# Two-layer modulated mixer network with a dense FFN and routed experts

A Trainium2 kernel in Tile, and a series of changes to it. Each change is traced through the code, then its result is given.

The kernel runs two mixer layers on 512 token columns kept transposed in `self.xT`. Layer 0 is followed by a dense FFN, and layer 1 by a mixture of eight experts on the last 256 tokens. Weights arrive by DMA in "raw" tiles, are split into high and low F32R parts in "whi" and "wlo" tiles, and feed several TensorE passes that add up in one PSUM bank, which ScalarE and VectorE then read. Modulation vectors land in `self.mod[l]`, four columns per chunk `n`, either by matmul (`ada_chunk`) or by products on VectorE and GpSimd (`ada_vec`). In `moe`, `expert` is a generator of 7 `up` and 14 `down` steps, and one two-block expert is interleaved with two small ones. Tracked reads and writes in code order and the slots of each tag order the work.

## The inputs

The reference program's inputs, by name, type and shape:

~~~text
x: float32 [1, 256, 1024]
c: float32 [1, 1024]
ctx: float32 [1, 256, 1024]
c_ctx: float32 [1024]
ada_w: float32 [2, 1024, 6144]
ada_b: float32 [2, 6144]
norm_mix: float32 [2, 1024]
norm_ffn: float32 [2, 1024]
w_in: float32 [2, 1024, 2416]
w_out: float32 [2, 1024, 1024]
ml_gate_b: float32 [2, 16]
ml_out_norm: float32 [2, 256]
mla_q_norm: float32 [2, 192]
mla_w_uq: float32 [2, 192, 384]
mla_kv_norm: float32 [2, 128]
mla_w_ukv: float32 [2, 128, 512]
mla_q_gain: float32 [2, 96]
mla_k_gain: float32 [2, 96]
sw_q_gain: float32 [2, 64]
sw_k_gain: float32 [2, 64]
sw_sink: float32 [2, 4]
lru_conv_w: float32 [2, 4, 256]
lru_conv_b: float32 [2, 256]
lru_wa: float32 [2, 2, 4, 64, 64]
lru_ba: float32 [2, 2, 256]
lru_wx: float32 [2, 2, 4, 64, 64]
lru_bx: float32 [2, 2, 256]
lru_lam: float32 [2, 2, 256]
ffn_w13: float32 [1, 1024, 5632]
ffn_w2: float32 [1, 2816, 1024]
moe_router: float32 [1, 1024, 8]
moe_router_b: float32 [1, 8]
moe_w13: float32 [1, 8, 1024, 7168]
moe_w2: float32 [1, 8, 3584, 1024]
~~~

## The kernel

This version passes the check below. Parts that the changes do not touch are left out, as marked.

~~~python
from contextlib import ExitStack, contextmanager
from itertools import chain
import numpy as np
import concourse.bass as bass
import concourse.tile as tile
from concourse import mybir
F32 = mybir.dt.float32
F32R = mybir.dt.float32r
I32 = mybir.dt.int32
AF = mybir.ActivationFunctionType
OP = mybir.AluOpType
AX = mybir.AxisListType
PSUM = bass.MemoryType.PSUM
D = 1024
KD = 8
NT = 512
CT, LT = slice(0, 256), slice(256, 512)
SEGS = (CT, LT)
EPS = 1e-6
D_FF = 2816
FE = 3584
NE = 8
CONST_COLS = {
# ... lines 24 to 28 left out
OFF, SPAN = {}, {}
# ... lines 30 to 36 left out
NCONST = _o
def shape_constants():
    c = np.zeros((128, NCONST), np.float32)
    def put(name, a):
        _, _, o, w = OFF[name]
        c[:a.shape[0], o:o + w] = a
# ... lines 43 to 77 left out
    put("iota", np.tile(np.arange(320), (128, 1)))
    put("idx8", np.tile(np.arange(8), (128, 1)))
    put("rev8", np.tile(8 - np.arange(8), (128, 1)))
    put("tri8", np.tile((np.arange(8)[None, :] < np.arange(8)[:, None]).reshape(1, 64), (128, 1)))
    return c
class Parts:
    def __init__(self, tiles, n):
        self.tiles, self.n = tiles, n
    def __getitem__(self, ix):
        _, k, *rest = ix
        return self.tiles[k // self.n][(slice(None), k % self.n, *rest)]
class Net:
    def __init__(self, tc, I, out, dbg=None, stage=99):
        self.tc, self.nc, self.I, self.out, self.dbg, self.stage = tc, tc.nc, I, out, dbg or {}, stage
        self.es = ExitStack()
        self.cp = self.es.enter_context(tc.tile_pool(name="const", bufs=1))
        self.cst = {}
        self.n = self.nsplit = self.pool_lo = 0
    @contextmanager
    def psum(self, name, **tags):
        with self.tc.tile_pool(name=name, bufs=1, space=PSUM) as self.ps:
            self.banks = tags
            yield
    def dump(self, name, ap, rows=None):
        if name in self.dbg:
            dst = self.dbg[name]
            self.nc.sync.dma_start(dst, ap)
    def C(self, name):
        g, o, _, w = OFF[name]
        return self.cst[g][:, o:o + w]
    def load_consts(self, group, mk):
        a, b = SPAN[group]
        self.cst[group] = mk("c_" + group, (128, b - a))
        self.nc.scalar.dma_start(self.cst[group], self.I["consts"][:, a:b])
    def bank(self, tag="A"):
        self.n += 1
        if tag not in self.banks:
            tag = next(iter(self.banks))
        return self.ps.tile([128, 512], F32, name=f"bank{tag}{self.n}", tag=tag, bufs=self.banks[tag])
    def load_w(self, shape, name, *parts):
        r = self.wp.tile(shape, F32, name=name, tag="raw", bufs=self.nraw)
        for d, src in parts:
            self.nc.sync.dma_start(d(r), src)
        return r
    def split_w(self, raw, shape, name):
# ... lines 123 to 125 left out
        with self.tc.high_priority(offset=self.ahead):
            for i in range(2):
                src = raw[:, i * n:(i + 1) * n]
                hi = self.wp.tile(sh, F32R, name=name + "h", tag="whi", bufs=self.nhl)
                lo = self.wp.tile(sh, F32R, name=name + "l", tag="wlo", bufs=self.nhl)
# ... lines 131 to 137 left out
    def raw(self, name, shape):
        return self.wp.tile(list(shape), F32, name=name, tag="raw", bufs=self.nraw)
    def weights(self, shape, name, src):
        with self.tc.high_priority(offset=self.ahead):
            r = self.load_w(shape, name, (lambda t: t, src))
        return self.split_w(r, shape, name)
    def setup(self):
        nc, cp, I = self.nc, self.cp, self.I
        self.load_consts("base", lambda n, s: cp.tile(list(s), F32, name=n))
        self.ident = self.C("ident")
        p1 = self.T2("p1", shape=(128, 128))
        p2 = self.T2("p2", shape=(128, 128))
        nc.gpsimd.memset(p2, 1.0)
        rr = lambda a: a.rearrange("(r p) -> r p", p=128)
        q = nc.scalar
        q.dma_start(p2[0:8], I["c"].rearrange("o (r p) -> (o r) p", p=128))
        q.dma_start(p2[8:16], rr(I["c_ctx"]))
        for l in range(2):
            o = l * 64
            q.dma_start(p1[o:o + 8], rr(I["norm_mix"][l]))
            q.dma_start(p1[o + 8:o + 16], rr(I["norm_ffn"][l]))
            q.dma_start(p1[o + 16:o + 64], rr(I["ada_b"][l]))
        f = lambda a: a.flatten_outer_dims()
        g = nc.gpsimd
        g.dma_start(p2[16:32], I["lru_conv_w"].rearrange("l j (c p) -> (l j c) p", p=128))
        g.dma_start(p2[32:36], I["lru_conv_b"].rearrange("l (c p) -> (l c) p", p=128))
        g.dma_start(p2[36:44], I["lru_ba"].rearrange("l d (c p) -> (l d c) p", p=128))
        g.dma_start(p2[44:52], I["lru_bx"].rearrange("l d (c p) -> (l d c) p", p=128))
        g.dma_start(p2[52:60], I["lru_lam"].rearrange("l d (c p) -> (l d c) p", p=128))
        g.dma_start(p2[60:64], I["ml_out_norm"].rearrange("l (c p) -> (l c) p", p=128))
        g.dma_start(p2[64:66], I["mla_kv_norm"])
        g.dma_start(p2[66:68], I["mla_q_norm"][:, 0:128])
        g.dma_start(p2[68:70, 0:64], I["mla_q_norm"][:, 128:192])
        g.dma_start(p2[70:72, 0:64], I["mla_q_gain"][:, 0:64])
        g.dma_start(p2[72:74, 0:64], I["mla_k_gain"][:, 0:64])
        g.dma_start(p2[74:76, 96:112], I["ml_gate_b"])
        self.pc1 = cp.tile([128, 128], F32, name="pc1")
        self.pc2 = cp.tile([128, 128], F32, name="pc2")
        for src, dst in ((p2, self.pc2), (p1, self.pc1)):
            b = self.bank()
            nc.tensor.transpose(b[:, 0:128], src, self.ident)
            nc.vector.tensor_copy(dst, b[:, 0:128])
        self.eps = cp.tile([128, 1], F32, name="eps")
        nc.vector.memset(self.eps, EPS)
        self.rowp = cp.tile([128, 2, 196], F32, name="rowp")
        o = 0
        for n, a, w in (("sw_q_gain", 0, 64), ("sw_k_gain", 0, 64), ("mla_q_gain", 64, 32), ("mla_k_gain", 64, 32),
                        ("sw_sink", 0, 4)):
            s = I[n][:, a:a + w]
            g.dma_start(self.rowp[:, :, o:o + w],
                        bass.AP(tensor=s.tensor, offset=s.offset, ap=[[0, 128], [s.shape[1] if a == 0 and w in (64, 4) else 96, 2], [1, w]]))
            o += w
        sl = cp.tile([128, 16], F32, name="sl")
        c16 = self.pc2[:, 0:16]
        nc.scalar.activation(sl, c16, AF.Exp, scale=-1.0)
        nc.vector.tensor_scalar(sl, sl, 1.0, None, op0=OP.add)
        nc.vector.reciprocal(sl, sl)
        nc.vector.tensor_tensor(sl, sl, c16, op=OP.mult)
        self.stat = cp.tile([128, 8, 4], F32R, name="stat")
        slv = sl.rearrange("p (s k) -> p k s", s=2)
        nc.scalar.activation(self.stat[:, :, 0:2], slv, AF.Copy)
        nc.vector.tensor_tensor(self.stat[:, :, 2:4], slv, self.stat[:, :, 0:2].bitcast(F32), op=OP.subtract)
        self.sl = sl
        self.mod = [cp.tile([128, 48, 2], F32, name=f"mod{l}") for l in range(2)]
        self.amod = {}
    def load_x(self):
        nc, cp = self.nc, self.cp
        self.xT = [cp.tile([128, NT], F32, name=f"xT{k}") for k in range(KD)]
        srcs = [self.I["ctx"], self.I["x"]]
        raws = []
        for s in range(2):
            raws.append(self.load_w([128, 2, D], f"xin{s}", (lambda t: t, srcs[s].rearrange("o (t p) d -> p (o t) d", p=128))))
        for k in range(KD):
            b = self.bank()
            for t in range(4):
                nc.tensor.transpose(b[:, t * 128:(t + 1) * 128], raws[t // 2][:, t % 2, k * 128:(k + 1) * 128], self.ident)
            if k % 2:
                nc.scalar.activation(self.xT[k], b, AF.Copy)
            else:
                nc.vector.tensor_copy(self.xT[k], b)
    def ada_src(self, l, n, u):
        return self.I["ada_w"][l, u * 512:(u + 1) * 512, n * 512:(n + 1) * 512].rearrange("(k p) c -> p k c", p=128)
    def ada_bias(self, l, n):
        o = l * 64 + 16 + 4 * n
        return self.pc1[:, o:o + 4].unsqueeze(2)
    def ada_chunk(self, l, n):
        nc = self.nc
        b = self.bank()
        for u in range(2):
            hi, lo = self.weights([128, 4, 512], "ada", self.ada_src(l, n, u))
            for k in range(4):
                for i, w in enumerate((hi, lo)):
                    nc.tensor.matmul(b[0:4], lhsT=self.stat[:, u * 4 + k, :], rhs=w[:, k, :],
                                     start=(u == 0 and k == 0 and i == 0), stop=(u == 1 and k == 3 and i == 1))
        row = self.wp.tile([4, 512], F32, name="adarow", tag="adat", bufs=1)
        nc.scalar.activation(row, b[0:4], AF.Copy)
        b2 = self.bank()
        for j in range(4):
            nc.tensor.matmul(b2[:, 2 * j:2 * j + 2], lhsT=row[:, j * 128:(j + 1) * 128],
                             rhs=self.C("sel4")[0:4], start=True, stop=True)
        nc.vector.tensor_tensor(self.mod[l][:, 4 * n:4 * n + 4, :], b2[:, 0:8].rearrange("p (j s) -> p j s", s=2),
                                self.ada_bias(l, n).to_broadcast([128, 4, 2]), op=OP.add)
    def ada_vec(self, l, n, mk, segs=(0, 1), pool_segs=()):
        nc = self.nc
        acc = mk("adaacc", (128, 2, 512))
        for u in range(2):
            r = mk("adav", (128, 4, 512))
            nc.sync.dma_start(r, self.ada_src(l, n, u))
            for k in range(4):
                for m in segs:
                    sc = self.sl[:, 8 * m + 4 * u + k:8 * m + 4 * u + k + 1]
                    a = acc[:, m]
                    first = u == 0 and k == 0
                    if m in pool_segs:
                        t = a
                        if not first:
                            t = mk("adat", (128, 512))
                        nc.gpsimd.tensor_scalar(t, r[:, k], sc, 1.0, op0=OP.mult, op1=OP.mult)
                        if not first:
                            nc.gpsimd.tensor_tensor(a, a, t, op=OP.add)
                    elif first:
                        nc.vector.tensor_scalar(a, r[:, k], sc, None, op0=OP.mult)
                    else:
                        nc.vector.scalar_tensor_tensor(a, r[:, k], sc, a, op0=OP.mult, op1=OP.add)
        m0, ns = segs[0], len(segs)
        with self.tc.high_priority():
            b = self.bank("C")
            for j in range(4):
                for m in segs:
                    nc.tensor.matmul(b[:, 2 * j + m:2 * j + m + 1], lhsT=acc[:, m, j * 128:(j + 1) * 128],
                                     rhs=self.C("ones")[:, 0:1], start=True, stop=True)
            nc.vector.tensor_tensor(self.mod[l][:, 4 * n:4 * n + 4, m0:m0 + ns],
                                    b[:, 0:8].rearrange("p (j s) -> p j s", s=2)[:, :, m0:m0 + ns],
                                    self.ada_bias(l, n).to_broadcast([128, 4, ns]), op=OP.add)
            if l == 1 and n >= 10:
                b = self.bank("C")
                nc.tensor.matmul(b, lhsT=self.C("ones"), rhs=acc[:, 0], start=True, stop=True)
                s = self.g2row[:, (n - 10) * 512:(n - 9) * 512]
                nc.vector.tensor_tensor(s, b, s, op=OP.add)
    def scale_mod(self, l, which, ns=2):
        a = self.cp.tile([128, 8, 2], F32, name=f"am{l}{which}")
        o = 8 + 24 * which
        g = self.pc1[:, l * 64 + 8 * which:l * 64 + 8 * which + 8].unsqueeze(2).to_broadcast([128, 8, ns])
        self.nc.vector.scalar_tensor_tensor(a[:, :, 0:ns], self.mod[l][:, o:o + 8, 0:ns], 1.0, g, op0=OP.add, op1=OP.mult)
        self.amod[l, which] = a
    def make_h(self, l, which, mk, segs=(0, 1)):
        nc = self.nc
        c0, c1 = (0 if 0 in segs else 256), 512
        w = c1 - c0
        t0 = c0 // 128
        acc = mk("sqa", F32)
        for k in range(KD):
            sq = acc if k == 0 else mk("sq", F32)
            nc.scalar.activation(sq[:, :w], self.xT[k][:, c0:c1], AF.Square)
            if k:
                (nc.gpsimd if k < KD - 1 else nc.vector).tensor_tensor(acc[:, :w], acc[:, :w], sq[:, :w], op=OP.add)
        b = self.bank()
        for t in range(w // 128):
            nc.tensor.matmul(b[:, t:t + 1], lhsT=acc[:, t * 128:(t + 1) * 128], rhs=self.C("ones")[:, 0:1], start=True, stop=True)
        rc = self.sm(f"rc{l}{which}", (128, 4))
        self.rstd(rc[:, t0:], b[:, 0:4 - t0], D)
        rs = self.bank()
        dg = mk("dgr", F32)
        for t in range(t0, 4):
            nc.vector.tensor_scalar(dg[:, t * 128:(t + 1) * 128], self.ident, rc[:, t:t + 1], None, op0=OP.mult)
        nc.tensor.matmul(rs[:, c0:], lhsT=self.C("ones"), rhs=dg[:, c0:], start=True, stop=True)
        a = self.amod[l, which]
        sh = 24 * which
        hh, hl = [], []
        for k in range(KD):
            h = mk(f"hh{k}", F32R)
            lo = mk(f"hl{k}", F32R)
            hA = mk("hA", F32)
            for s in segs:
                m = 1 - s
                c = SEGS[s]
                nc.vector.scalar_tensor_tensor(hA[:, c], self.xT[k][:, c], a[:, k, m:m + 1], rs[:, c], op0=OP.mult, op1=OP.mult)
                shc = self.mod[l][:, sh + k, m:m + 1]
                nc.scalar.activation(h[:, c], hA[:, c], AF.Identity, bias=shc)
                nc.vector.scalar_tensor_tensor(lo[:, c], hA[:, c], shc, h[:, c].bitcast(F32), op0=OP.add, op1=OP.subtract)
            hh.append(h)
            hl.append(lo)
        return hh, hl
    def mm3(self, out, whi, wlo, hhi, hlo, start, stop):
        t = self.nc.tensor
        t.matmul(out, lhsT=whi, rhs=hhi, start=start, stop=False)
        t.matmul(out, lhsT=whi, rhs=hlo, start=False, stop=False)
        t.matmul(out, lhsT=wlo, rhs=hhi, start=False, stop=stop)
    N2, N6 = 31, 7
    def T2(self, name, dt=F32, shape=(128, NT)):
        return self.mp.tile(list(shape), dt, name=name, tag="t2", bufs=self.N2)
    def T6(self, name, shape):
        return self.mp.tile(list(shape), F32, name=name, tag="t6", bufs=self.N6)
    def win_unit(self, l, segs, name):
        W = sum(w for _, _, w in segs)
        with self.tc.high_priority(offset=self.ahead):
            r = self.load_w([128, 8, W], name,
                            *[(lambda t, o=o, w=w: t[:, :, o:o + w],
                               self.I["w_in"][l, :, c:c + w].rearrange("(k p) c -> p k c", p=128)) for o, c, w in segs])
        return self.split_w(r, [128, 8, W], name)
    def proj_T(self, w, a, b, c0=0):
        hi, lo = w
        bk = self.bank()
        for k in range(KD):
            self.mm3(bk[0:b - a, c0:], hi[:, k, a:b], lo[:, k, a:b], self.hh[k][:, c0:], self.hl[k][:, c0:],
                     k == 0, k == KD - 1)
        return bk
    def proj_N(self, w, t, W):
        hi, lo = w
        bk = self.bank()
        T = self.nc.tensor
        s = slice(t * 128, (t + 1) * 128)
        for k in range(KD):
            T.matmul(bk[:, :W], lhsT=self.hh[k][:, s], rhs=hi[:, k, :], start=(k == 0), stop=False)
            T.matmul(bk[:, :W], lhsT=self.hh[k][:, s], rhs=lo[:, k, :], start=False, stop=False)
            T.matmul(bk[:, :W], lhsT=self.hl[k][:, s], rhs=hi[:, k, :], start=False, stop=(k == KD - 1))
        return bk
    def emit_y(self, i, y, c0):
        nc, mp = self.nc, self.mp
        hi = self.T2(f"yh{i}", F32R)
        lo = self.T2(f"yl{i}", F32R)
        nc.scalar.activation(hi[:, c0:], y[:, c0:], AF.Copy)
        nc.vector.tensor_tensor(lo[:, c0:], y[:, c0:], hi[:, c0:].bitcast(F32), op=OP.subtract)
        self.yh[i], self.yl[i] = hi, lo
    def rstd(self, out, ss, dim):
        V = self.nc.vector
        n = ss.shape[-1]
        x, u = (self.mp.tile([128, n], F32, name=f"nw{i}", tag=f"nw{i}", bufs=2) for i in range(2))
        yi = self.mp.tile([128, n], I32, name="nwi", tag="nwi", bufs=2)
# ... lines 367 to 374 left out
    def tables(self, l):
# ... lines 376 to 379 left out
        sw = mp.tile([128, 192], F32, name="gsw")
# ... lines 381 to 385 left out
        self.tab = mp.tile([128, 2, 4, 192], F32, name="tab")
# ... lines 387 to 390 left out
    def mlstm_gates(self, l, gs):
# ... lines 392 to 399 left out
        V = nc.vector
# ... lines 401 to 405 left out
        def scan(dst, d0, d1, init, op0, op1):
            V.tensor_tensor_scan(dst[0:32], d0(0, None), d1(0, None), init, op0=op0, op1=op1)
            r = dst[32:64]
            V.tensor_tensor_scan(r[:, CT][:, ::-1], d0(1, CT), d1(1, CT), init, op0=op0, op1=op1)
            V.tensor_tensor_scan(r[:, LT][:, ::-1], d0(1, LT), d1(1, LT), r[:, 0:1], op0=op0, op1=op1)
        def view(t):
            return lambda d, s: t[0:32] if d == 0 else t[32:64, s][:, ::-1]
# ... lines 413 to 422 left out
        self.acol = mp.tile([128, 4, 64], F32, name="acol")
        self.emcol = mp.tile([128, 4, 64], F32, name="emcol")
# ... lines 425 to 427 left out
    def mlstm(self, l, full):
        nc, mp = self.nc, self.mp
        V = nc.vector
# ... lines 431 to 437 left out
        for h in range(4):
            hp = slice(64 * (h % 2), 64 * (h % 2) + 64)
            E = [self.T6(f"E{d}", (128, nsl, 128)) for d in range(2)]
# ... lines 441 to 488 left out
            for d in range(2):
# ... lines 490 to 497 left out
                den = mp.tile([128, nt], F32, name="den", tag="den", bufs=4)
# ... lines 499 to 504 left out
                else:
                    tmp = mp.tile([128, nt, 64], F32, name="htmp", tag="htmp", bufs=2)
# ... lines 507 to 511 left out
        ss = mp.tile([128, nt * 4], F32, name="hss")
# ... lines 513 to 525 left out
    def attend(self, i0, full, heads, sink=None):
        nc, mp = self.nc, self.mp
        V = nc.vector
# ... lines 529 to 531 left out
        for t in tt:
            nk = 2 if t < 2 else 4
            w = nk * 128
            sm = mp.tile([128, 4], F32, name="sm", tag="sm", bufs=4)
            ob = self.bank("B")
            nm = mp.tile([128, 4], F32, name="nm", tag="nm", bufs=4)
            for h, (qT, kT, vv, oc) in enumerate(heads):
# ... lines 539 to 550 left out
                P = self.T2("P")
# ... lines 552 to 555 left out
                PT = self.T2("PT")
# ... lines 557 to 563 left out
            if sink is not None:
                es = mp.tile([128, 4], F32, name="es", tag="es", bufs=2)
# ... lines 566 to 584 left out
    def rope(self, dst, x, parts, t0, nf, tmp):
        nc = self.nc
        nt, nh, w = x.shape[1:]
        pr = lambda a: a.rearrange("p t h (a s f) -> p (t h a) s f", s=2, f=nf)
        nc.scalar.activation(pr(tmp), pr(x)[:, :, ::-1, :], AF.Copy)
        for a, z, o in parts:
            tb = lambda i: self.tab[:, i, t0:t0 + nt, o:o + w].unsqueeze(2).to_broadcast([128, nt, z - a, w])
            nc.gpsimd.tensor_tensor(tmp[:, :, a:z], tmp[:, :, a:z], tb(1), op=OP.mult)
            nc.vector.tensor_tensor(x[:, :, a:z], x[:, :, a:z], tb(0), op=OP.mult)
        nc.vector.tensor_tensor(dst, x, tmp, op=OP.add)
    def mla(self, l, full):
        nc, mp = self.nc, self.mp
        V = nc.vector
# ... lines 598 to 603 left out
        Q = self.T6("Q", (128, nq, 4, 96))
        K = self.T6("K", (128, 4, 4, 96))
# ... lines 606 to 620 left out
        kr = mp.tile([128, 4, 1, 32], F32, name="kr")
        V.tensor_copy(kr.rearrange("p t h c -> p (t h c)"), bk[:, 0:128])
        n1, n2 = 16, nq * 4
        ss = mp.tile([128, n1 + 2 * n2 + 4], F32, name="mss")
# ... lines 625 to 633 left out
        sq = mp.tile([128, 4, 32], F32, name="krsq")
# ... lines 635 to 638 left out
        def bc(a, z, w):
            return ss[:, a:z].unsqueeze(2).to_broadcast([128, z - a, w])
# ... lines 641 to 647 left out
        self.rope(kr, kr, ((0, 1, 160),), 0, 8, mp.tile([128, 4, 1, 32], F32, name="krt"))
        nc.gpsimd.tensor_copy(K[:, :, :, 64:96], kr.to_broadcast([128, 4, 4, 32]))
        gq = mp.tile([96, 1], F32, name="gq")
# ... lines 651 to 665 left out
    def swa(self, l, full):
        nc, mp = self.nc, self.mp
        V = nc.vector
        t0 = 0 if full else 2
        X = self.swx
# ... lines 671 to 673 left out
        ss = mp.tile([128, 24], F32, name="xss")
# ... lines 675 to 695 left out
    def lru_params(self, l):
# ... lines 697 to 705 left out
        t = mp.tile([128, 4], F32, name="lamt")
        self.nsp = mp.tile([128, 8], F32, name="nsp")
# ... lines 708 to 714 left out
    def lru_gates(self, l):
        nc, mp = self.nc, self.mp
        V = nc.vector
# ... lines 718 to 739 left out
    def lru_scan(self, l):
        nc, mp = self.nc, self.mp
        V = nc.vector
# ... lines 743 to 766 left out
    def lru_out(self, full):
        nc = self.nc
        c0 = 0 if full else 256
        cs = slice(c0, NT)
        for c in range(2):
            h = self.hsc[c, 0]
            nc.gpsimd.tensor_tensor(h[:, cs], h[:, cs], self.hsc[c, 1][:, cs], op=OP.add)
            nc.vector.tensor_tensor(h[:, cs], self.gg[c][:, cs], h[:, cs], op=OP.mult)
    def mixer(self, l, full):
        nc, mp = self.nc, self.mp
        A = nc.scalar.activation
        V = nc.vector
# ... lines 779 to 782 left out
        T = self.T2
# ... lines 784 to 853 left out
        b = self.bank("B")
        one = self.C("ones")[:, 0:1]
        for t in range(4):
            s = slice(t * 128, (t + 1) * 128)
            if t >= t0:
                nc.tensor.matmul(b[:, t:t + 1], lhsT=sa[:, s], rhs=one, start=True, stop=False)
                nc.tensor.matmul(b[:, t:t + 1], lhsT=sb[0:64, s], rhs=one[0:64], start=False, stop=True)
            nc.tensor.matmul(b[:, 4 + t:5 + t], lhsT=sc[:, s], rhs=one, start=True, stop=True)
        rs = self.mla_rs = mp.tile([128, 8], F32, name="mrs")
        self.rstd(rs[:, t0:4], b[:, t0:4], 192)
# ... lines 864 to 881 left out
    def w_out(self, l, full):
        nc = self.nc
        q0 = 0 if full else 256
        for u in range(4):
            hi, lo = self.weights([128, 8, 256], "wo", self.I["w_out"][l, :, u * 256:(u + 1) * 256].rearrange("(k p) c -> p k c", p=128))
            for j in range(2):
                m = 2 * u + j
                b = self.bank()
                for k in range(KD):
                    s = slice(j * 128, j * 128 + 128)
                    self.mm3(b[:, q0:], hi[:, k, s], lo[:, k, s], self.yh[k][:, q0:], self.yl[k][:, q0:], k == 0, k == KD - 1)
                for sg in ((0, 1) if full else (1,)):
                    c = SEGS[sg]
                    nc.vector.scalar_tensor_tensor(self.xT[m][:, c], b[:, c], self.mod[l][:, 16 + m, 1 - sg:2 - sg],
                                                   self.xT[m][:, c], op0=OP.mult, op1=OP.add)
    def ffn(self, l, fp):
        nc = self.nc
        w13, w2 = self.I["ffn_w13"][0], self.I["ffn_w2"][0]
        for f0, nf in ((0, 8), (8, 8), (16, 6)):
            uh, ul = [], []
            for p in range(nf // 2):
                c = (f0 + 2 * p) * 128
                ws = []
                for o, n in ((0, "wa"), (D_FF, "wg")):
                    ws.append(self.weights([128, 8, 256], n, w13[:, o + c:o + c + 256].rearrange("(k p) c -> p k c", p=128)))
                for j in range(2):
                    s = slice(j * 128, j * 128 + 128)
                    bs = []
                    for hi, lo in ws:
                        b = self.bank()
                        for k in range(KD):
                            self.mm3(b, hi[:, k, s], lo[:, k, s], self.hh[k], self.hl[k], k == 0, k == KD - 1)
                        bs.append(b)
                    sg = fp.tile([128, NT], F32, name="sg", tag="sg", bufs=2)
                    nc.scalar.activation(sg, bs[1], AF.Silu)
                    u = fp.tile([128, NT], F32, name="u", tag="u", bufs=2)
                    nc.vector.tensor_tensor(u, bs[0], sg, op=OP.mult)
                    hi = fp.tile([128, NT], F32R, name="uh", tag="uT", bufs=18)
                    lo = fp.tile([128, NT], F32R, name="ul", tag="uT", bufs=18)
                    nc.scalar.activation(hi, u, AF.Copy)
                    nc.vector.tensor_tensor(lo, u, hi.bitcast(F32), op=OP.subtract)
                    uh.append(hi)
                    ul.append(lo)
            for q in range(4):
                hi, lo = self.weights([128, nf, 256], "w2", w2[f0 * 128:(f0 + nf) * 128, q * 256:(q + 1) * 256]
                                      .rearrange("(k p) c -> p k c", p=128))
                for j in range(2):
                    m = 2 * q + j
                    s = slice(j * 128, j * 128 + 128)
                    b = self.bank()
                    for k in range(nf):
                        self.mm3(b, hi[:, k, s], lo[:, k, s], uh[k], ul[k], k == 0, k == nf - 1)
                    for sg in range(2):
                        c = SEGS[sg]
                        nc.vector.scalar_tensor_tensor(self.xT[m][:, c], b[:, c], self.mod[l][:, 40 + m, 1 - sg:2 - sg],
                                                       self.xT[m][:, c], op0=OP.mult, op1=OP.add)
    U2 = 29
    def S2(self, name, dt=F32, shape=(128, NT)):
        return self.mp.tile(list(shape), dt, name=name, tag="u2", bufs=self.U2)
    def sm(self, name, shape, dt=F32):
        return self.mp.tile(list(shape), dt, name=name)
    def route(self):
        nc = self.nc
        V = nc.vector
# ... lines 946 to 951 left out
        nc.scalar.activation(rh, rt, AF.Copy)
        V.tensor_tensor(rl, rt, rh.bitcast(F32), op=OP.subtract)
        lg = self.sm("lg", (128, 2, 8))
        b = self.bank()
        for t in range(2):
            c = slice(256 + t * 128, 384 + t * 128)
            o = b[:, t * 8:t * 8 + 8]
            for k in range(KD):
                nc.tensor.matmul(o, lhsT=self.hh[k][:, c], rhs=rh[:, k], start=(k == 0), stop=False)
                nc.tensor.matmul(o, lhsT=self.hh[k][:, c], rhs=rl[:, k], start=False, stop=False)
                nc.tensor.matmul(o, lhsT=self.hl[k][:, c], rhs=rh[:, k], start=False, stop=(k == KD - 1))
        b8 = lambda a: a.unsqueeze(1).to_broadcast([128, 2, 8])
        c8 = lambda a: a.unsqueeze(2).to_broadcast([128, 2, 8])
        V.tensor_tensor(lg, b[:, 0:16].rearrange("p (t e) -> p t e", e=8), b8(rb), op=OP.add)
        rev = self.C("rev8")
# ... lines 967 to 977 left out
        g = self.sm("g12", (128, 2, 2))
        V.tensor_tensor(g[:, 1], m[:, 1], m[:, 0], op=OP.subtract)
        nc.scalar.activation(g[:, 1], g[:, 1], AF.Exp)
        V.tensor_scalar(g[:, 0], g[:, 1], 1.0, None, op0=OP.add)
# ... lines 982 to 1034 left out
    def tokens(self):
# ... lines 1036 to 1052 left out
        for t in range(2):
            c = slice(256 + t * 128, 384 + t * 128)
            for hf in range(2):
# ... lines 1056 to 1058 left out
                bs.append(b)
        self.xt, self.acc = [self.xT[0:2], self.xT[2:4]], [self.xT[4:6], self.xT[6:8]]
        for i, b in enumerate(bs):
            nc.scalar.activation(self.xt[i // 2][i % 2], b, AF.Copy)
        for i in range(4):
            nc.gpsimd.memset(self.acc[i // 2][i % 2], 0.0)
    def gather(self, blocks):
        nc = self.nc
        W = sum(64 if hv else 128 for _, _, hv in blocks)
        G = self.mp.tile([128, 2, 256], F32R, name="G", tag="G", bufs=2)
        o = 0
        res = []
        for r, base, hv in blocks:
            n = 64 if hv else 128
            for t in range(2):
                nc.vector.tensor_scalar(G[:, t, o:o + n], self.C("iota")[:, base:base + n], self.inf[:, 1, t, r:r + 1],
                                        self.inf[:, 0, t, r:r + 1], op0=OP.is_equal, op1=OP.mult)
            gt = self.mp.tile([128, 256], F32R, name="GT", tag="GT", bufs=5)
            b = self.bank("B")
            for t in range(2):
                src = G[:, t, o:o + n].bitcast(F32)
                if hv:
                    g2 = self.mp.tile([128, 2, 64], F32, name="g2", tag="g2", bufs=2)
                    nc.vector.tensor_copy(g2, src.unsqueeze(1).to_broadcast([128, 2, 64]))
                    src = g2.rearrange("p a b -> p (a b)")
                nc.tensor.transpose(b[:, t * 128:(t + 1) * 128], src, self.ident)
            nc.scalar.activation(gt, b[:, 0:256], AF.Copy)
            x = self.mp.tile([128, 8, 1 if hv else 2, 128], F32R, name="xe", tag="xs" if hv else "xe", bufs=3 if hv else 2)
            res.append(dict(r=r, hv=hv, o=o, n=n, gt=gt, x=x))
            o += n
        for k in range(KD):
            b = self.bank("B")
            bv = b.rearrange("p (i s) -> p i s", i=2)
            for i in range(2):
                for t in range(2):
                    nc.tensor.matmul(bv[:, i, 0:W], lhsT=self.ht[i][t][:, k * 128:(k + 1) * 128], rhs=G[:, t, 0:W],
                                     start=(t == 0), stop=(t == 1))
            for i, q in enumerate(res):
                src = bv[:, :, q["o"]:q["o"] + q["n"]]
                dst = q["x"][:, k].rearrange("p a b -> p (a b)").rearrange("p (i s) -> p i s", i=2)
                if (k + i) % 2:
                    nc.scalar.activation(dst, src, AF.Copy)
                else:
                    nc.vector.tensor_copy(dst, src)
        return res
    def passes(self, out, x, hv, hi, lo, start, stop):
        t = self.nc.tensor
        if hv:
            t.matmul(out, lhsT=x[0], rhs=hi, start=start, stop=False)
            t.matmul(out, lhsT=x[0], rhs=lo, start=False, stop=stop)
        else:
            t.matmul(out, lhsT=x[0], rhs=hi, start=start, stop=False)
            t.matmul(out, lhsT=x[0], rhs=lo, start=False, stop=False)
            t.matmul(out, lhsT=x[1], rhs=hi, start=False, stop=stop)
    def up(self, blocks, j):
        nc = self.nc
        V = nc.vector
        reg = self.reg[blocks[0]["r"]]
        w13 = self.I["moe_w13"][0]
        bs = {}
        for i, o in enumerate((FE, 0)):
            for bl in blocks:
                bs[id(bl), i] = self.bank()
            for u in range(2):
                hi, lo = self.weights([128, 4, 512], "w13", w13[bass.ds(reg, 1), u * 512:(u + 1) * 512, o + j * 512:o + (j + 1) * 512]
                                      .rearrange("o (k p) c -> p (o k) c", p=128))
                for bl in blocks:
                    for k in range(4):
                        x = bl["x"][:, u * 4 + k]
                        self.passes(bs[id(bl), i], [x[:, q] for q in range(x.shape[1])], bl["hv"], hi[:, k], lo[:, k],
                                    u == 0 and k == 0, u == 1 and k == 3)
        if j:
            self.turn(blocks)
        for bl in blocks:
            bg, ba = bs[id(bl), 0], bs[id(bl), 1]
            sg, u = self.S2("sg"), self.S2("u")
            n = bl["n"]
            if bl["hv"]:
                nc.scalar.activation(sg[0:64], bg[64:128], AF.Copy)
                V.tensor_tensor(sg[0:64], bg[0:64], sg[0:64], op=OP.add)
                nc.scalar.activation(u[0:64], ba[64:128], AF.Copy)
                V.tensor_tensor(u[0:64], ba[0:64], u[0:64], op=OP.add)
                nc.scalar.activation(sg[0:64], sg[0:64], AF.Silu)
                V.tensor_tensor(u[0:64], u[0:64], sg[0:64], op=OP.mult)
            else:
                nc.scalar.activation(sg, bg, AF.Silu)
                V.tensor_tensor(u, ba, sg, op=OP.mult)
            bl["t"] = u
    def turn(self, blocks):
        nc = self.nc
        for bl in blocks:
            u, n = bl["t"], bl["n"]
            b = self.bank("B")
            bv = b[:, 0:4 * n].rearrange("p (f s) -> p f s", f=4)
            for f in range(4):
                nc.tensor.transpose(bv[:, f], u[0:n, f * 128:(f + 1) * 128], self.ident[0:n, 0:n])
            if bl["hv"]:
                us = self.S2("us", F32R, (128, 4, 128))
                hi, lo = us[:, :, 0:64], us[:, :, 64:128]
                ut = [us]
            else:
                ut = [self.S2("uh", F32R, (128, 4, 128)), self.S2("ul", F32R, (128, 4, 128))]
                hi, lo = ut
            nc.scalar.activation(hi, bv, AF.Copy)
            nc.vector.tensor_tensor(lo, bv, hi.bitcast(F32), op=OP.subtract)
            bl.setdefault("u", []).append(ut)
    def down(self, blocks, q, st):
        hi, lo = self.weights([128, 2, D], "w2", self.I["moe_w2"][0][bass.ds(self.reg[blocks[0]["r"]], 1), q * 256:(q + 1) * 256, :]
                              .rearrange("o (k p) c -> p (o k) c", p=128))
        if q == 0:
            st[:] = [[self.bank("B") for _ in range(2)] for _ in blocks]
        for bl, ys in zip(blocks, st):
            u = bl["u"][q // 2]
            for k in range(2):
                for c in range(2):
                    s = slice(c * 512, c * 512 + 512)
                    self.passes(ys[c], [x[:, 2 * (q % 2) + k] for x in u], bl["hv"], hi[:, k, s], lo[:, k, s],
                                q == 0 and k == 0, q == 13 and k == 1)
    def scatter(self, blocks, st):
        nc = self.nc
        V = nc.vector
        r0 = blocks[0]["r"]
        for c in range(2):
            ys = []
            for y in st:
                yh, yl = self.S2("yh", F32R), self.S2("yl", F32R)
                nc.scalar.activation(yh, y[c], AF.Copy)
                V.tensor_tensor(yl, y[c], yh.bitcast(F32), op=OP.subtract)
                ys.append((yh, yl))
            for t in range(2):
                b = self.bank("B")
                for i, bl in enumerate(blocks):
                    g = bl["gt"][:, t * 128:(t + 1) * 128]
                    nc.tensor.matmul(b, lhsT=g, rhs=ys[i][0], start=(i == 0), stop=False)
                    nc.tensor.matmul(b, lhsT=g, rhs=ys[i][1], start=False, stop=(i == len(blocks) - 1))
                a = self.acc[t][c]
                V.scalar_tensor_tensor(a, b, self.inf[:, 2, t, r0:r0 + 1], a, op0=OP.mult, op1=OP.add)
    def expert(self, blocks):
        st = []
        for j in range(7):
            yield self.up(blocks, j)
        for q in range(14):
            if q == 13:
                self.down(blocks, q, st)
                yield self.scatter(blocks, st)
            else:
                self.down(blocks, q, st)
                if q == 0:
                    self.turn(blocks)
                yield
    def moe(self):
        nc = self.nc
        self.route()
        self.tokens()
        a = self.gather([(0, 0, False), (0, 128, True), (5, 0, True)])
        b = self.gather([(6, 0, True), (1, 0, False)])
        big = self.expert(a[0:2])
        few = chain(self.expert(a[2:3]), self.expert(b[0:1]))
        for _ in big:
            for _ in range(2):
                next(few, None)
        todo = b[1:2]
        for nxt in ((2, 3), (4, 7), ()):
            for i, x in enumerate(todo):
                last = i == len(todo) - 1
                for j, _ in enumerate(self.expert([x])):
                    if last and j == 12 and nxt:
                        todo = self.gather([(r, 0, r > 4) for r in nxt])
        more = nc.values_load(self.pi[0:1, 8:9], min_val=0, max_val=1,
                              skip_runtime_bounds_check_because="a comparison's result")
        with self.tc.If(more > 0):
            for r, base, hv in ((0, 192, True), (1, 128, False), (2, 128, True), (5, 64, True), (6, 64, True)):
                for _ in self.expert(self.gather([(r, base, hv)])):
                    pass
        out = self.out
        for t in range(2):
            for c in range(2):
                a = self.acc[t][c]
                nc.vector.tensor_tensor(a, a, self.g2row[:, c * 512:(c + 1) * 512], op=OP.mult)
                nc.vector.tensor_tensor(a, a, self.xt[t][c], op=OP.add)
                nc.sync.dma_start(out[t * 128:(t + 1) * 128, c * 512:(c + 1) * 512], a)
    def ada_mix(self, name, shape):
        if name == "adav":
            return self.raw(name, shape)
        return self.wp.tile(list(shape), F32, name=name, tag=name, bufs=1)
    def ffn_h(self, fp):
        return lambda n, dt: fp.tile([128, NT], dt, name=n, tag="t2", bufs=21)
    def run(self):
        tc = self.tc
        pool = tc.tile_pool
        self.g2row = self.cp.tile([128, D], F32, name="g2row")
        s = self.I["ada_b"]
        self.nraw, self.nhl, self.ahead = 3, 4, 400
        with pool(name="weights", bufs=1) as self.wp:
            with pool(name="mix0", bufs=1) as self.mp, self.psum("pmix0", A=3, B=4, C=1):
                self.setup()
                self.nc.gpsimd.dma_start(self.g2row, bass.AP(tensor=s.tensor, offset=s.offset + 6 * D + 5 * D, ap=[[0, 128], [1, D]]))
                self.load_x()
                for n in range(4):
                    self.ada_chunk(0, n)
                self.scale_mod(0, 0)
                self.load_consts("mix", self.sm)
                self.hh, self.hl = self.make_h(0, 0, self.T2)
                self.mixer(0, True)
                for n in range(4, 12):
                    self.ada_vec(0, n, self.ada_mix, pool_segs=(1,))
                self.ahead = 0
                if "y" in self.dbg:
                    self.dump_y("y")
                self.w_out(0, True)
            self.ahead = 400
            self.scale_mod(0, 1)
            with pool(name="ffn0", bufs=1) as fp, pool(name="ffn0s", bufs=1) as self.mp, self.psum("pffn", A=7, C=1):
                self.hh, self.hl = self.make_h(0, 1, self.ffn_h(fp))
                self.ffn(0, fp)
                for n in range(12):
                    self.ada_vec(1, n, lambda nm, sh: fp.tile(list(sh), F32, name=nm, tag=nm, bufs=2), (0, 1) if n < 4 else (0,), (1,))
                self.scale_mod(1, 0)
                self.scale_mod(1, 1, 1)
            with pool(name="mix1", bufs=1) as self.mp, self.psum("pmix1", A=3, B=5):
                self.load_consts("mix", self.sm)
                self.hh, self.hl = self.make_h(1, 0, self.T2)
                self.mixer(1, False)
                if "y1" in self.dbg:
                    self.dump_y("y1", 256)
                self.w_out(1, False)
        if self.stage >= 3:
            self.nraw, self.nhl, self.pool_lo = 4, 4, 6
            with pool(name="wmoe", bufs=1) as self.wp, pool(name="moe", bufs=1) as self.mp, self.psum("pmoe", A=8):
                self.load_consts("moe", self.sm)
                self.hh, self.hl = self.make_h(1, 1, self.S2, (1,))
                self.moe()
        self.es.close()
    def dump_y(self, name, c0=0):
        for k in range(8):
            t = self.T2("t")
            self.nc.vector.tensor_tensor(t[:, c0:], self.yh[k][:, c0:].bitcast(F32), self.yl[k][:, c0:].bitcast(F32), op=OP.add)
            self.nc.sync.dma_start(self.dbg[name][k][:, c0:], t[:, c0:])
def kernel(**inputs):
    import concourse.bacc as bacc
    from concourse.bass_utils import run_bass_kernel_spmd
    nc = bacc.Bacc("TRN2", target_bir_lowering=False, num_devices=1)
    arrays = {k: np.ascontiguousarray(v) for k, v in inputs.items()}
    arrays["consts"] = shape_constants()
    I = {k: nc.dram_tensor(f"in_{k}_dram", a.shape, mybir.dt.from_np(a.dtype), kind="ExternalInput").ap()
         for k, a in arrays.items()}
    out = nc.dram_tensor("out_0_dram", (256, D), F32, kind="ExternalOutput").ap()
    with tile.TileContext(nc) as tc:
        Net(tc, I, out).run()
    r = run_bass_kernel_spmd(nc, [{f"in_{k}_dram": a for k, a in arrays.items()}], core_ids=[0])
    return r.results[0]["out_0_dram"].reshape(1, 256, D)
~~~

## The check

Each version is built for the chip and then run in the instruction-level simulator with its race detector on. The run must end, and the outputs must be finite and agree with the reference within bounds. A version can fail by a data race (a PSUM bank conflict among them), a semaphore race, a deadlock, NaN or inf, wrong values, a read of memory that it has not written, or a refusal by the build. The simulator fills memory that was never written with NaN and refuses most reads of bytes that still belong to an earlier tile. Tile gives a tile its slot at its first write; tiles of one tag take their slots in the order in which the code first writes them, while other ready work may be reordered; a deadlock over slots is found when the kernel is built.

## Change 1, to the kernel above

~~~diff
--- before.py
+++ after.py
@@ -220,9 +220,9 @@
     def ada_bias(self, l, n):
         o = l * 64 + 16 + 4 * n
         return self.pc1[:, o:o + 4].unsqueeze(2)
-    def ada_chunk(self, l, n):
+    def ada_chunk(self, l, n, tag="A"):
         nc = self.nc
-        b = self.bank()
+        b = self.bank(tag)
         for u in range(2):
             hi, lo = self.weights([128, 4, 512], "ada", self.ada_src(l, n, u))
             for k in range(4):
@@ -231,7 +231,7 @@
                                      start=(u == 0 and k == 0 and i == 0), stop=(u == 1 and k == 3 and i == 1))
         row = self.wp.tile([4, 512], F32, name="adarow", tag="adat", bufs=1)
         nc.scalar.activation(row, b[0:4], AF.Copy)
-        b2 = self.bank()
+        b2 = self.bank(tag)
         for j in range(4):
             nc.tensor.matmul(b2[:, 2 * j:2 * j + 2], lhsT=row[:, j * 128:(j + 1) * 128],
                              rhs=self.C("sel4")[0:4], start=True, stop=True)
@@ -1237,10 +1237,6 @@
                 nc.vector.tensor_tensor(a, a, self.g2row[:, c * 512:(c + 1) * 512], op=OP.mult)
                 nc.vector.tensor_tensor(a, a, self.xt[t][c], op=OP.add)
                 nc.sync.dma_start(out[t * 128:(t + 1) * 128, c * 512:(c + 1) * 512], a)
-    def ada_mix(self, name, shape):
-        if name == "adav":
-            return self.raw(name, shape)
-        return self.wp.tile(list(shape), F32, name=name, tag=name, bufs=1)
     def ffn_h(self, fp):
         return lambda n, dt: fp.tile([128, NT], dt, name=n, tag="t2", bufs=21)
     def run(self):
@@ -1260,8 +1256,8 @@
                 self.load_consts("mix", self.sm)
                 self.hh, self.hl = self.make_h(0, 0, self.T2)
                 self.mixer(0, True)
-                for n in range(4, 12):
-                    self.ada_vec(0, n, self.ada_mix, pool_segs=(1,))
+                for n in range(4, 10):
+                    self.ada_chunk(0, n, "C")
                 self.ahead = 0
                 if "y" in self.dbg:
                     self.dump_y("y")
@@ -1271,8 +1267,11 @@
             with pool(name="ffn0", bufs=1) as fp, pool(name="ffn0s", bufs=1) as self.mp, self.psum("pffn", A=7, C=1):
                 self.hh, self.hl = self.make_h(0, 1, self.ffn_h(fp))
                 self.ffn(0, fp)
+                mk = lambda nm, sh: fp.tile(list(sh), F32, name=nm, tag=nm, bufs=2)
+                for n in (10, 11):
+                    self.ada_vec(0, n, mk)
                 for n in range(12):
-                    self.ada_vec(1, n, lambda nm, sh: fp.tile(list(sh), F32, name=nm, tag=nm, bufs=2), (0, 1) if n < 4 else (0,), (1,))
+                    self.ada_vec(1, n, mk, (0, 1) if n < 4 else (0,))
                 self.scale_mod(1, 0)
                 self.scale_mod(1, 1, 1)
             with pool(name="mix1", bufs=1) as self.mp, self.psum("pmix1", A=3, B=5):
~~~

Modulation chunks 4 to 9 of layer 0 move to `ada_chunk` on bank "C", chunks 10 and 11 move to `ada_vec` after `ffn(0, fp)`, and GpSimd's share is dropped. Two things are to be checked: whether `b` and `b2` can take turns in the single "C" bank, and whether every column of `self.mod[0]` that `ffn` reads is written before that read.

In `ada_chunk`, sixteen matmuls fill `b`, and its only reader is `nc.scalar.activation(row, b[0:4], AF.Copy)`. The four matmuls into `b2` take `row` as `lhsT`, so `b` has been read before they can start. `b2` is read once, by the add into `self.mod[l]`, ahead of the next call's `b`. One tile of "C" is live at a time, and the turns hold.

Chunk `n` writes columns `4 * n:4 * n + 4`, so chunks 0 to 9 fill columns 0 to 39 of `self.mod[0]`. `w_out`, `scale_mod(0, 1)` and `make_h` read within that range.

`ffn` reads `self.mod[l][:, 40 + m, 1 - sg:2 - sg]` with `m` from 0 to 7, which is columns 40 to 47. Their only writers are the two calls `self.ada_vec(0, n, mk)`, placed after `self.ffn(0, fp)`. A write later in the code is ordered behind the earlier read, whatever its priority. No line clears the tile, so the first `q` step reads column 40 before anything has written it; a chip would scale by leftover bytes.

Verdict: it reads memory that it has not written, or goes out of bounds.

Result: the version read memory that it had not written, or went out of bounds.

~~~text
RuntimeError: Attempt to read data for sbuf tensor mod0_117 (id: 16) accessed memory that's uninitialized
~~~

## Change 2, to the kernel above

~~~diff
--- before.py
+++ after.py
@@ -251,7 +251,7 @@
                     if m in pool_segs:
                         t = a
                         if not first:
-                            t = mk("adat", (128, 512))
+                            t = self.wp.tile([128, 512], F32, name="adat", tag="adat", bufs=1)
                         nc.gpsimd.tensor_scalar(t, r[:, k], sc, 1.0, op0=OP.mult, op1=OP.mult)
                         if not first:
                             nc.gpsimd.tensor_tensor(a, a, t, op=OP.add)
@@ -260,20 +260,19 @@
                     else:
                         nc.vector.scalar_tensor_tensor(a, r[:, k], sc, a, op0=OP.mult, op1=OP.add)
         m0, ns = segs[0], len(segs)
-        with self.tc.high_priority():
-            b = self.bank("C")
-            for j in range(4):
-                for m in segs:
-                    nc.tensor.matmul(b[:, 2 * j + m:2 * j + m + 1], lhsT=acc[:, m, j * 128:(j + 1) * 128],
-                                     rhs=self.C("ones")[:, 0:1], start=True, stop=True)
-            nc.vector.tensor_tensor(self.mod[l][:, 4 * n:4 * n + 4, m0:m0 + ns],
-                                    b[:, 0:8].rearrange("p (j s) -> p j s", s=2)[:, :, m0:m0 + ns],
-                                    self.ada_bias(l, n).to_broadcast([128, 4, ns]), op=OP.add)
-            if l == 1 and n >= 10:
-                b = self.bank("C")
-                nc.tensor.matmul(b, lhsT=self.C("ones"), rhs=acc[:, 0], start=True, stop=True)
-                s = self.g2row[:, (n - 10) * 512:(n - 9) * 512]
-                nc.vector.tensor_tensor(s, b, s, op=OP.add)
+        b = self.bank()
+        for j in range(4):
+            for m in segs:
+                nc.tensor.matmul(b[:, 2 * j + m:2 * j + m + 1], lhsT=acc[:, m, j * 128:(j + 1) * 128],
+                                 rhs=self.C("ones")[:, 0:1], start=True, stop=True)
+        nc.vector.tensor_tensor(self.mod[l][:, 4 * n:4 * n + 4, m0:m0 + ns],
+                                b[:, 0:8].rearrange("p (j s) -> p j s", s=2)[:, :, m0:m0 + ns],
+                                self.ada_bias(l, n).to_broadcast([128, 4, ns]), op=OP.add)
+        if l == 1 and n >= 10:
+            b = self.bank()
+            nc.tensor.matmul(b, lhsT=self.C("ones"), rhs=acc[:, 0], start=True, stop=True)
+            s = self.g2row[:, (n - 10) * 512:(n - 9) * 512]
+            nc.vector.tensor_tensor(s, b, s, op=OP.add)
     def scale_mod(self, l, which, ns=2):
         a = self.cp.tile([128, 8, 2], F32, name=f"am{l}{which}")
         o = 8 + 24 * which
~~~

In `ada_vec`, "adat" becomes a one-slot tile of `self.wp`, the banks come from the default tag, and the high-priority block is removed. Two things are to be checked: whether the single "adat" slot, shared with `adarow`, is freed before each new first write, and whether `ada_vec`'s "A" banks are obtained and released in code order beside those of the surrounding matmuls.

`ada_vec` makes an "adat" tile only for `m` in `pool_segs`, and not on the first of eight passes: seven per chunk, in chunks 4 to 11 of layer 0 and chunks 0 to 3 of layer 1. Each is written by `nc.gpsimd.tensor_scalar` and read once, by the following `nc.gpsimd.tensor_tensor(a, a, t, op=OP.add)`, which needs no further slot. `adarow` is last read by the four `b2` matmuls of its own `ada_chunk` call. At each first write in code order no earlier "adat" tile has a reader left, so one slot is enough.

`self.bank()` takes "A", with 3 slots in pmix0 and 7 in pffn. A bank of `ada_vec` is filled by matmuls on `acc` and read by the add into `self.mod[l]`. In layer 1 with `n >= 10` the second bank is first written after that read in the code. One bank of `ada_vec` is live at a time. The banks of `w_out` come later in tag order, and those of `ffn` have had their last reads earlier. The `ada_vec` matmuls wait on nothing from `w_out`, so no circle forms.

Verdict: it passes the check.

Result: the version passed the check.

## Change 3, on top of change 2

~~~diff
--- before.py
+++ after.py
@@ -239,7 +239,7 @@
                                 self.ada_bias(l, n).to_broadcast([128, 4, 2]), op=OP.add)
     def ada_vec(self, l, n, mk, segs=(0, 1), pool_segs=()):
         nc = self.nc
-        acc = mk("adaacc", (128, 2, 512))
+        acc = self.wp.tile([128, 2, 512], F32, name="adaacc", tag="adaacc", bufs=1)
         for u in range(2):
             r = mk("adav", (128, 4, 512))
             nc.sync.dma_start(r, self.ada_src(l, n, u))
@@ -934,7 +934,7 @@
                         c = SEGS[sg]
                         nc.vector.scalar_tensor_tensor(self.xT[m][:, c], b[:, c], self.mod[l][:, 40 + m, 1 - sg:2 - sg],
                                                        self.xT[m][:, c], op0=OP.mult, op1=OP.add)
-    U2 = 29
+    U2 = 25
     def S2(self, name, dt=F32, shape=(128, NT)):
         return self.mp.tile(list(shape), dt, name=name, tag="u2", bufs=self.U2)
     def sm(self, name, shape, dt=F32):
@@ -1082,7 +1082,7 @@
                     src = g2.rearrange("p a b -> p (a b)")
                 nc.tensor.transpose(b[:, t * 128:(t + 1) * 128], src, self.ident)
             nc.scalar.activation(gt, b[:, 0:256], AF.Copy)
-            x = self.mp.tile([128, 8, 1 if hv else 2, 128], F32R, name="xe", tag="xs" if hv else "xe", bufs=3 if hv else 2)
+            x = self.mp.tile([128, 8, 1 if hv else 2, 128], F32R, name="xe", tag="xs" if hv else "xe", bufs=3)
             res.append(dict(r=r, hv=hv, o=o, n=n, gt=gt, x=x))
             o += n
         for k in range(KD):
@@ -1126,8 +1126,6 @@
                         x = bl["x"][:, u * 4 + k]
                         self.passes(bs[id(bl), i], [x[:, q] for q in range(x.shape[1])], bl["hv"], hi[:, k], lo[:, k],
                                     u == 0 and k == 0, u == 1 and k == 3)
-        if j:
-            self.turn(blocks)
         for bl in blocks:
             bg, ba = bs[id(bl), 0], bs[id(bl), 1]
             sg, u = self.S2("sg"), self.S2("u")
@@ -1142,11 +1140,6 @@
             else:
                 nc.scalar.activation(sg, bg, AF.Silu)
                 V.tensor_tensor(u, ba, sg, op=OP.mult)
-            bl["t"] = u
-    def turn(self, blocks):
-        nc = self.nc
-        for bl in blocks:
-            u, n = bl["t"], bl["n"]
             b = self.bank("B")
             bv = b[:, 0:4 * n].rearrange("p (f s) -> p f s", f=4)
             for f in range(4):
@@ -1159,7 +1152,7 @@
                 ut = [self.S2("uh", F32R, (128, 4, 128)), self.S2("ul", F32R, (128, 4, 128))]
                 hi, lo = ut
             nc.scalar.activation(hi, bv, AF.Copy)
-            nc.vector.tensor_tensor(lo, bv, hi.bitcast(F32), op=OP.subtract)
+            V.tensor_tensor(lo, bv, hi.bitcast(F32), op=OP.subtract)
             bl.setdefault("u", []).append(ut)
     def down(self, blocks, q, st):
         hi, lo = self.weights([128, 2, D], "w2", self.I["moe_w2"][0][bass.ds(self.reg[blocks[0]["r"]], 1), q * 256:(q + 1) * 256, :]
@@ -1201,10 +1194,7 @@
                 self.down(blocks, q, st)
                 yield self.scatter(blocks, st)
             else:
-                self.down(blocks, q, st)
-                if q == 0:
-                    self.turn(blocks)
-                yield
+                yield self.down(blocks, q, st)
     def moe(self):
         nc = self.nc
         self.route()
@@ -1236,10 +1226,6 @@
                 nc.vector.tensor_tensor(a, a, self.g2row[:, c * 512:(c + 1) * 512], op=OP.mult)
                 nc.vector.tensor_tensor(a, a, self.xt[t][c], op=OP.add)
                 nc.sync.dma_start(out[t * 128:(t + 1) * 128, c * 512:(c + 1) * 512], a)
-    def ada_mix(self, name, shape):
-        if name == "adav":
-            return self.raw(name, shape)
-        return self.wp.tile(list(shape), F32, name=name, tag=name, bufs=1)
     def ffn_h(self, fp):
         return lambda n, dt: fp.tile([128, NT], dt, name=n, tag="t2", bufs=21)
     def run(self):
@@ -1249,7 +1235,7 @@
         s = self.I["ada_b"]
         self.nraw, self.nhl, self.ahead = 3, 4, 400
         with pool(name="weights", bufs=1) as self.wp:
-            with pool(name="mix0", bufs=1) as self.mp, self.psum("pmix0", A=3, B=4, C=1):
+            with pool(name="mix0", bufs=1) as self.mp, self.psum("pmix0", A=3, B=5):
                 self.setup()
                 self.nc.gpsimd.dma_start(self.g2row, bass.AP(tensor=s.tensor, offset=s.offset + 6 * D + 5 * D, ap=[[0, 128], [1, D]]))
                 self.load_x()
@@ -1260,7 +1246,7 @@
                 self.hh, self.hl = self.make_h(0, 0, self.T2)
                 self.mixer(0, True)
                 for n in range(4, 12):
-                    self.ada_vec(0, n, self.ada_mix, pool_segs=(1,))
+                    self.ada_vec(0, n, self.raw, pool_segs=(1,))
                 self.ahead = 0
                 if "y" in self.dbg:
                     self.dump_y("y")
~~~

`adaacc` gets one `self.wp` slot, mix0's "adav" uses `self.raw`, pmix0 drops "C" for a fifth "B" bank, `turn` is folded into `up`, and `U2` and "xe" counts change. Two things are to be checked: whether each `adaacc` is fully read before the next chunk's first write, and whether 25 "u2" slots cover the tiles that interleaved `expert` generators keep live.

Chunk `n` first writes its `acc` at `u` and `k` of 0. Its last readers are the matmuls with `lhsT=acc[:, m, j * 128:(j + 1) * 128]`, and in layer 1 with `n >= 10` one more with `rhs=acc[:, 0]`. All stand inside the same call, and they wait only for `acc` and an "A" bank, which the adds free. So 20 chunks pass through the slot one by one; with `segs` of `(0,)`, only `acc[:, 0]` is written and read.

The pair's `up` adds three "u2" tiles per step, and two steps of the small expert follow each. At `j` of 5 the peak is 15 + 2 + 2 beside six: 25. At `j` of 6, 18 tiles, the first block's two and the small expert's five fill all 25, while the second block's `sg` and `u` still need two.

The small expert's `down` at `q` of 5 and of 7 are last readers of one tile each and create no "u2" tile or bank. Before `q` of 7, the pair's waiting `down` at `q` of 0 holds two of four "whi" and "wlo" slots; the other two carry `q` of 7. Both tiles come free.

Verdict: it passes the check.

Result: the version passed the check.
